# A change to a kernel

A Trainium2 kernel in raw Bass. Each change is traced through the code before it is run; then its result is given, and at the end why.

## The inputs

From the reference program:

~~~python
D_MODEL = 2048
BATCH = 1
SEQ = 512
DEPTH = 1
N_MIXERS = 3
HEAD_DIM = 64
N_HEADS = D_MODEL // HEAD_DIM
BRANCH = N_HEADS * HEAD_DIM
N_KV_A = N_HEADS // 8
KV_A = N_KV_A * HEAD_DIM
WINDOW = 128
BLOCK = 128
NORM_EPS = 1e-6
NEG = -1e30
A_COLS = BRANCH + 2 * KV_A + BRANCH
B_COLS = 4 * BRANCH
C_COLS = 4 * BRANCH + N_HEADS
DEPTH_2 = 2
MEM_TOKENS = 256
EPS = 1e-6
ROPE_THETA = 10000.0
Q_BLOCK = 128
MLA_HEADS = D_MODEL // 256
QK_NOPE_DIM = 128
QK_ROPE_DIM = 64
QK_HEAD_DIM = QK_NOPE_DIM + QK_ROPE_DIM
V_HEAD_DIM = 128
Q_LORA_RANK = D_MODEL // 4
KV_LORA_RANK = D_MODEL // 8
MLA_WIDTH = MLA_HEADS * V_HEAD_DIM
CONV_WIDTH = D_MODEL // 4
CONV_K = 3
MEM_HEADS = 4
MEM_HEAD_DIM = D_MODEL // 16
MEM_WIDTH = MEM_HEADS * MEM_HEAD_DIM
MIX_WIDTH = MLA_WIDTH + CONV_WIDTH + MEM_WIDTH
IN_SPLITS = (Q_LORA_RANK, KV_LORA_RANK, QK_ROPE_DIM, CONV_WIDTH, CONV_WIDTH, CONV_WIDTH, MEM_WIDTH, MIX_WIDTH)
_drawn_inputs = setup_inputs
def setup_inputs(seed=0):
    out = dict(first_inputs(seed))
    for name, value in second_inputs(seed + 1).items():
        if name != "x":
            out[name + "_2"] = value
    return out
def setup_inputs(seed=0):
    import zlib
    import numpy as np
    out = dict(_drawn_inputs(seed))
    spreads = {}
    factors = {'q_norm_g_2': 8.0, 'kv_norm_g_2': 8.0, 'mem_norm_g_2': 8.0, 'post_norm_g_2': 3.068}
    for name, (base, spread) in spreads.items():
        noise = np.random.default_rng([zlib.crc32(name.encode()), seed]).standard_normal(out[name].shape)
        drawn = base * np.exp(spread * noise) if base else spread * noise
        out[name] = __import__('jax').numpy.asarray(drawn.astype(out[name].dtype))
    for name, factor in factors.items():
        out[name] = (out[name] * factor).astype(out[name].dtype)
    return out
~~~

## The kernel

This version passes the check below. Parts that the changes do not touch are left out, as marked.

~~~python
def build(nc, xT, memT, mem, pos, gains, gain_row, sinks, consts, window, w1, w2, out):
    from contextlib import ExitStack
    import numpy as np
    import concourse.bass as bass
    from concourse import mybir
    F32, F32R, I32 = mybir.dt.float32, mybir.dt.float32r, mybir.dt.int32
    ACT = mybir.ActivationFunctionType
    ALU = mybir.AluOpType
    AX = mybir.AxisListType
    P = 128
    D, S, MEM = 2048, 512, 256
    KT, TB, MB = D // P, S // P, MEM // P
# ... lines 13 to 18 left out
    LAYERS, MLA, MH, CT = 2, 8, 4, 4
    WO, MEMORY, QL, KVL, KPE, CONV, QM, HEAD = 0, 16, 25, 29, 31, 32, 44, 48
    N2 = HEAD + 3 * MLA
    KEYS, VALUES, MVT = (1, 3, 5, 7), (8, 0, 2, 4, 6), (4, 3, 3, 3, 3)
# ... lines 23 to 30 left out
    VALUES_AT, WEIGHTS_AT = (4, 9), (14, 12)
# ... lines 32 to 34 left out
    IDENT, ONES, SLOPE, FREQ, PHASE, SIGN, C_COLS = 0, 128, 256, 288, 289, 290, 291
# ... lines 36 to 42 left out
    def chunk1(p, i=0):
        new = isinstance(i, int) and i == 0 and p < 2
        return Chunk(i * 2 + p, p % 2, i + p // 2, i + p // 2, None if new else 2)
    def chunk2(l, p, i=0, stride=0):
        slot = p % 2
        memory = p // N2 + (p % N2 >= QL)
# ... lines 49 to 57 left out
    POSTN, PREN, QN, KVN = 2, 3, 4, 5
# ... lines 59 to 64 left out
    ODD = KT // 2
# ... lines 66 to 73 left out
    def sq_no(l, which):
        return l * SQ_LAYER + (0, KT, 2 * KT, 2 * KT + QRT, SQ_LAYER)[which - 2]
    def loads_of(l, w):
        slot = w % XR
        return slot, l * len(range(slot, ODD, XR)) + (w // XR + 1)
# ... lines 79 to 83 left out
    with ctx:
# ... lines 85 to 93 left out
        h_hi, h_lo = sb("h_hi", KT * S, F32R), sb("h_lo", KT * S, F32R)
# ... lines 95 to 102 left out
        cst, ones_r = sb("cst", C_COLS), sb("ones_r", P, F32R, at=c0 + 4 * ONES)
# ... lines 104 to 107 left out
        zt, posi = sb("zt", S, at=zt0), sb("posi", S, I32, at=zt0)
# ... lines 109 to 118 left out
        post_row = (cs, zt, dg, sqacc)
# ... lines 120 to 122 left out
        memrow1 = sb("memrow1", D, at=m1 + 2048)
        memrow0, sqx = sb("memrow0", D, at=a0 + 8192), sb("sqx", 4 * S, at=a0)
        kt = sb("kt", 2 * S, at=a0)
        x_rows, x_piece = sb("x_rows", TB * D, at=m0), [sb(f"x_piece{n}", 4 * S, at=a0 + 8192 * n) for n in range(2)]
# ... lines 127 to 139 left out
        mv, mk = sb("mv", MB * 512, at=a0 + 8192), sb("mk", MH * MEM, at=a0 + 12288)
        mv_lo, mk_lo = sb("mv_lo", MB * 512, F32R, at=a0 + 8192), sb("mk_lo", MH * MEM, F32R, at=a0 + 12288)
        mk_hi, mv_hi, ptm_lo = (sb(n, 2 * S, F32R, at=g0 + (MLA + 2 * i) * 4 * S)
                                for i, n in enumerate(("mk_hi", "mv_hi", "ptm_lo")))
        ptm_hi = sb("ptm_hi", MB * S, F32R, at=a0 + 4096)
# ... lines 145 to 150 left out
        ident, ones = cst[:, IDENT:IDENT + P], cst[:, ONES:ONES + P]
        ms, r, nt, half = st[:, 0:4], st[:, 4:8], st[:, 8:12], st[:, 12:16]
        mx, nm, ls, es, rl = (st[:, 16 + 8 * i:24 + 8 * i] for i in range(5))
        ss, r_rows = st[:, 56:58], st[:, 58:62]
# ... lines 155 to 157 left out
        ov = [ctx.enter_context(nc.psum_tensor(f"ov{s}", [P, 512], F32)) for s in range(2)]
        sc = ctx.enter_context(nc.psum_tensor("sc", [P, 2048], F32))
        def bank(b, n=512, off=0):
            return sc[:, 512 * b + off:512 * b + off + n]
        def tile(t, n=S):
            return slice(t * n, (t + 1) * n) if isinstance(t, int) else bass.ds(t * n, n)
        last_sums = [[bank(b) for b in range(TB)], (acc[0][:, :], ov[1][:, :], acc[1][:, :], ov[0][:, :])]
# ... lines 165 to 168 left out
        def row_part(b, n):
            return slice(b * D + n * 512, b * D + (n + 1) * 512)
# ... lines 171 to 177 left out
        def sem(name):
            return ctx.enter_context(nc.semaphore(name))
        loaded = [sem("loaded0"), sem("loaded1")]
        consts_in, pos_in, gains_in, window_in = (sem(f"{n}_in") for n in ("consts", "pos", "gains", "window"))
        x_in = [sem(f"x_in{c}") for c in range(len(X_PARTS))]
        first_in = [[sem(f"first_in{s}{n}") for n in range(2)] for s in range(2)]
        hi_first, lo_first = ([sem(f"{n}0"), sem(f"{n}1")] for n in ("hi_first", "lo_first"))
        memrows_in, memory_in, residual_in = sem("memrows_in"), sem("memory_in"), [sem(f"residual_in{n}") for n in range(XR)]
        x_last_in = [sem(f"x_last_in{c}") for c in range(4)]
        x_stored, stored_first, stored, out_stored = (sem(f"{n}_stored") for n in ("x", "residual_first", "residual", "out"))
        waited = sem("waited")
        hi_done, lo_done, chunk_done, hi_half = sem("hi_done"), sem("lo_done"), sem("chunk_done"), sem("hi_half")
        evacuated = [sem("evacuated0"), sem("evacuated1")]
        squared, added, sums_done, ms_done, rs_done = (
            sem(n) for n in ("squared", "added", "sums_done", "ms_done", "rs_done"))
        x_squared, x_added = sem("x_squared"), sem("x_added")
        diag_done, r_done, norm_link, half_set = (sem(n) for n in ("diag_done", "r_done", "norm_link", "half_set"))
        h_hi_done, h_even, h_odd, h_done = (sem(n) for n in ("h_hi_done", "h_even", "h_odd", "h_done"))
        y_hi_done, y_done, h_half_read = sem("y_hi_done"), sem("y_done"), sem("h_half_read")
        mem_ss, r_mem_done = sem("mem_ss"), sem("r_mem_done")
        m_normed, m_hi_done, m_done, mk_in = (sem(n) for n in ("m_normed", "m_hi_done", "m_done", "mk_in"))
        scaled, x_new = sem("scaled"), sem("x_new")
        row_done, row_squared, row_scaled, row_link, row_ready = (
            sem(n) for n in ("row_done", "row_squared", "row_scaled", "row_link", "row_ready"))
# ... lines 202 to 207 stand in the diff
        turned1, pt1_out, pt1_in, values1, tanh1, y1 = (
            sem(n) for n in ("turned1", "pt1_out", "pt1_in", "values1", "tanh1", "y1"))
        lat_normed, lat_hi_done, lat_done = sem("lat_normed"), sem("lat_hi_done"), sem("lat_done")
        mkv_hi_done, mkv_lo_done, qm_hi_done, ptm_hi_done = (sem(n) for n in ("mkv_hi_done", "mkv_lo_done", "qm_hi_done", "ptm_hi_done"))
        kr_link, kr_hi_done, conv_link, u_pad = (sem(n) for n in ("kr_link", "kr_hi_done", "conv_link", "u_pad"))
        scores_m, soft_m_link, shift_m, exp_m, probs_m, turned_m, ptm_done, values_m, om_done = (
            sem(n) for n in ("scores_m", "soft_m_link", "shift_m", "exp_m", "probs_m", "turned_m", "ptm_done", "values_m", "om_done"))
        qk_hi_done, rot_link, qr_hi_done, qk_done, v_done = (sem(n) for n in ("qk_hi_done", "rot_link", "qr_hi_done", "qk_done", "v_done"))
        v_first_lo, v_second_hi, v_second_lo = sem("v_first_lo"), sem("v_second_hi"), sem("v_second_lo")
        scores2, soft2_link, shift2, exp2 = (sem(n) for n in ("scores2", "soft2_link", "shift2", "exp2"))
        turned2, pt2_out, pt2_in, pt2_hi, pt2_lo, values2, tanh2, gate_b, y_a, y_b = (
            sem(n) for n in ("turned2", "pt2_out", "pt2_in", "pt2_hi", "pt2_lo", "values2", "tanh2", "gate_b", "y_a", "y_b"))
# ... lines 220 to 222 left out
        def _(sp):
# ... lines 224 to 244 left out
            sp.dma_start(cst[:, :], consts).then_inc(consts_in, 16)
            load(chunk1(2), w1[:, 2, :])
            load(chunk1(3), w1[:, 3, :])
# ... lines 248 to 270 left out
            def load1(j, i):
                load(chunk1(j, i), w1[:, bass.ds(i * 2 + j, 1), :])
            for i in (2, 3):
                for j in range(2):
                    load(chunk1(j, i), w1[:, i * 2 + j, :])
# ... lines 276 to 325 left out
            for n in range(2 * TB):
                part = tile(n, D // 2)
# ... lines 328 to 331 left out
        def _(pool):
# ... lines 333 to 356 left out
            pool.wait_ge(lo_done, chunk1(PAIR1).n + 1)
# ... lines 358 to 408 left out
        def _(pe):
# ... lines 410 to 413 left out
            def passes(to, w_hi, w_lo, x_hi, x_lo, first, last, w_moves=False):
                for n, (a, b) in enumerate(((w_hi, x_hi), (w_hi, x_lo), (w_lo, x_hi))):
                    a, b = (b, a) if w_moves else (a, b)
                    ins = pe.matmul(to, a, b, start=first and n == 0, stop=last and n == 2)
                return ins
            def k_tile(c, k, x_hi, x_lo, first, last):
                w, x = tile(k, P), tile(k)
                return passes(acc[c.slot][:, :], hi[c.slot][:, w], lo[c.slot][:, w], x_hi[:, x], x_lo[:, x], first, last)
# ... lines 422 to 433 left out
            def features(c, x_hi, x_lo, meanwhile=(), last_reader=False):
                begin(c)
                for k in range(KT):
                    for pause, other in meanwhile:
# ... lines 438 to 443 left out
            def features_first():
                c, d, lag = chunk1(0), chunk1(1), 4
# ... lines 446 to 451 left out
                for k in range(KT + lag):
                    if k < KT:
                        wait_piece(c, k)
                        pe.wait_ge((h_even, h_odd)[k % 2], k // 2 + 1)
                        ins = k_tile(c, k, h_hi, h_lo, k == 0, k == KT - 1)
                        if k == KT - 1:
                            ins.then_inc(chunk_done, 1)
                    if k >= lag:
                        wait_piece(d, k - lag)
                        ins = k_tile(d, k - lag, h_hi, h_lo, k == lag, k == KT + lag - 1)
                ins.then_inc(chunk_done, 1)
            def features_behind_x(c, d, before):
                ahead, behind = KT // 2, 3
                begin(c)
                for k in range(ahead):
                    pe.wait_ge(h_done, before + (k + 1))
                    k_tile(c, k, h_hi, h_lo, k == 0, False)
                begin(d)
                for k in range(ahead - behind):
                    k_tile(d, k, h_hi, h_lo, k == 0, False)
                for k in range(ahead, KT):
                    pe.wait_ge(h_done, before + (k + 1))
                    ins = k_tile(c, k, h_hi, h_lo, False, k == KT - 1)
                    if k == KT - 1:
                        ins.then_inc(chunk_done, 1)
                    k_tile(d, k - behind, h_hi, h_lo, False, False)
                for k in range(KT - behind, KT):
                    ins = k_tile(d, k, h_hi, h_lo, False, k == KT - 1)
                ins.then_inc(chunk_done, 1)
            def rows(c, at, tiles, to, x_hi, x_lo, n, meanwhile=()):
                pe.wait_ge(lo_done, c.n + 1)
                cols = CW // tiles
                for b in range(n // P):
                    for pause, other in meanwhile:
                        if b == pause:
                            other()
                    for j in range(tiles):
                        w, x = tile(j, cols), slice((at + j) * n + b * P, (at + j) * n + (b + 1) * P)
                        ins = passes(to(b), hi[c.slot][:, w], lo[c.slot][:, w], x_hi[:, x], x_lo[:, x],
                                     at + j == 0, at + j == KT - 1, True)
                ins.then_inc(chunk_done, 1)
            def rows_low_last(c, tiles, to, x_hi, x_lo, n, meanwhile):
                pe.wait_ge(hi_done, c.n + 1)
                cols = CW // tiles
                for low_ in range(2):
                    if low_:
                        pe.wait_ge(lo_done, c.n + 1)
                    for b in range(n // P):
                        for pause, other in meanwhile:
# ... lines 501 to 505 left out
                                ins = pe.matmul(to(b), x_hi[:, x], lo[c.slot][:, w], start=False, stop=False)
                            else:
                                pe.matmul(to(b), x_hi[:, x], hi[c.slot][:, w], start=j == 0, stop=False)
                                pe.matmul(to(b), x_lo[:, x], hi[c.slot][:, w], start=False, stop=False)
                ins.then_inc(chunk_done, 1)
            def sums(count_on, squares, of=sqacc, one=ones_r[:, 0:1].bitcast(F32)):
                pe.wait_ge(count_on, squares)
                for b in range(TB):
                    ins = pe.matmul(ov[0][:, b:b + 1], of[:, tile(b, P)], one, start=True, stop=True)
# ... lines 515 to 521 stand in the diff
                pe.wait_ge(diag_done, no + 1)
# ... lines 523 to 534 stand in the diff
                for b in range(TB):
                    for par in range(2):
                        to = bank(2 * par + b // 2, 256, b % 2 * 256)
                        q, k = tile(par * TB + b, P), slice(b * P, b * P + 256)
                        pe.matmul(to, q1[:, q], k_hi[:, k], start=True, stop=False)
                        ins = pe.matmul(to, q1[:, q], k_lo[:, k], start=False, stop=True)
                ins.then_inc(scores1, 1)
            def values_first(i):
                pe.wait_ge(pt1_in, i * (QUADS * 16) + QUADS * 16)
                pe.wait_ge(vcur_done, i * 2 + 2)
                pe.wait_ge(y1, i + 1)
                for kb in range(TB):
                    at, n = 2 * kb * BLK, (2 if kb < TB - 1 else 1) * BLK
                    for par, rows_ in enumerate(HALVES):
                        to = ov[par][rows_, kb * P:kb * P + QUADS * n].rearrange("p (b a i) -> p a b i", a=QUADS, i=BLK)
# ... lines 550 to 554 left out
            def pair(i, first):
                features(chunk1(PAIR1, i), h_hi, h_lo,
                         meanwhile=[(9, lambda: spread(1, ov[1][:, 0:MEM], MEM, zt))] if first else [])
                features(chunk1(PAIR1 + 1, i), h_hi, h_lo,
                         meanwhile=[(6, lambda: scores_first(i))] if first else
# ... lines 560 to 563 left out
            features(q_a, h_hi, h_lo)
            features(q_b, h_hi, h_lo, meanwhile=[(6, lambda: scores_first(A)), (10, lambda: values_first(A - 1))])
            features(z_a, h_hi, h_lo, meanwhile=[(10, lambda: scores_first(B))])
            features(z_b, h_hi, h_lo, meanwhile=[(3, lambda: values_first(A))], last_reader=True)
            def high(c, k, first):
                pe.matmul(acc[c.slot][:, :], hi[c.slot][:, tile(k, P)], h_hi[:, tile(k)], start=first, stop=False)
                pe.matmul(acc[c.slot][:, :], hi[c.slot][:, tile(k, P)], h_lo[:, tile(k)], start=False, stop=False)
            def low(c, k, last):
                return pe.matmul(acc[c.slot][:, :], lo[c.slot][:, tile(k, P)], h_hi[:, tile(k)], start=False, stop=last)
            def features_behind_y(l, p, before, last_values, values_at):
                c, d, lag, more = chunk2(l, p), chunk2(l, p + 1), KT // 2, 3
                begin(c)
                for k in range(KT - 1):
                    if k == values_at:
                        last_values()
                    pe.wait_ge(y_done, before + (k + 1))
                    k_tile(c, k, h_hi, h_lo, k == 0, False)
# ... lines 581 to 588 left out
                k_tile(c, KT - 1, h_hi, h_lo, False, True).then_inc(chunk_done, 1)
# ... lines 590 to 595 left out
            def out_product(l):
                with pe.Fori(1, KT // 2) as i:
                    for p in range(2):
                        features(chunk2(l, WO + p, i, 2), h_hi, h_lo)
            features_behind_y(0, WO, 0, lambda: values_first(B), 11)
            for l in range(LAYERS):
                out_product(l)
                def memory_keys(c, to, pause=0, meanwhile=None):
                    ch = chunk2(l, MEMORY + KEYS[c])
                    pe.wait_ge(lo_done, ch.n + 1)
                    for k in range(KT):
                        if k == pause and meanwhile is not None:
                            meanwhile()
# ... lines 609 to 611 left out
                def memory_values(c):
                    ch = chunk2(l, MEMORY + VALUES[c])
                    first, last = VALUES[c] == min(VALUES), VALUES[c] == max(VALUES)
                    pe.wait_ge(lo_done, ch.n + 1)
                    for b in range(MB):
                        for j in range(MVT[c]):
                            k = sum(MVT[:c]) + j
                            w, x = tile(j), slice(k * MEM + b * P, k * MEM + (b + 1) * P)
                            ins = passes(bank(2 + b), hi[ch.slot][:, w], lo[ch.slot][:, w], m_hi[:, x], m_lo[:, x],
                                         first and j == 0, last and j == MVT[c] - 1, True)
                    ins.then_inc(chunk_done, 1)
                pe.wait_ge(m_done, l * ODD + ODD)
                memory_values(1)
                sums(added, sq_no(l, PREN) + 2)
                memory_keys(0, ov[1][:, 0:MEM], 12, lambda: spread_parts(norm_no(l, POSTN), bank(0)))
                memory_values(2)
                memory_keys(1, ov[1][:, MEM:2 * MEM])
                memory_values(3)
                memory_keys(2, bank(1, MEM))
                memory_values(4)
                memory_keys(3, bank(1, MEM, MEM))
                memory_values(0)
                features_behind_x(chunk2(l, QL), chunk2(l, QL + 1), l * KT)
                features_low_last(chunk2(l, QL + 2), h_hi, h_lo)
                features(chunk2(l, QL + 3), h_hi, h_lo, meanwhile=[(12, lambda: sums(added, sq_no(l, QN) + 2))])
                def spread_prenorm():
                    pe.wait_ge(mk_in, l * 2 + 2)
                    spread_parts(norm_no(l, PREN), bank(1))
                features(chunk2(l, KVL), h_hi, h_lo, meanwhile=[(8, spread_prenorm)])
                sums(added, sq_no(l, KVN) + 2, qacc)
                features(chunk2(l, KVL + 1), h_hi, h_lo)
                spread_parts(norm_no(l, QN), bank(0))
                features(chunk2(l, KPE), h_hi, h_lo)
                sums(added, sq_no(l, KVN) + (KVRT + 2), qacc)
                with pe.Fori(0, CT // 2) as i:
                    for j in range(6):
                        features(chunk2(l, CONV + j, i, 6), h_hi, h_lo)
                spread_parts(norm_no(l, KVN), bank(1), dg_kv_lo)
                def scores_mem(c):
# ... lines 651 to 653 left out
                    for b in range(TB):
                        q, k = tile(b, P), tile(c, MEM)
                        ins = passes(bank(b, MEM), qm_hi[:, q], qm_lo[:, q], mk_hi[:, k], mk_lo[:, k], True, True)
                    ins.then_inc(scores_m, 1)
                def turn_mem(c):
                    pe.wait_ge(probs_m, l * MH + (c + 1))
                    for b in range(TB):
                        for k in range(MB):
                            ins = pe.transpose(bank(b, P, k * P), prob_m[:, b * MEM + k * P:b * MEM + (k + 1) * P], ident)
                    ins.then_inc(turned_m, 1)
                def values_mem(c):
                    pe.wait_ge(ptm_done, l * MH + (c + 1))
                    pe.wait_ge(om_done, l * MH + (c + 1))
                    pe.wait_ge(mkv_lo_done, l * 2 + 2)
                    for k in range(MB):
                        w = slice(k * 512 + c * P, k * 512 + (c + 1) * P)
                        ins = passes(ov[0][:, :], mv_hi[:, w], mv_lo[:, w], ptm_hi[:, tile(k)], ptm_lo[:, tile(k)],
                                     k == 0, k == MB - 1)
                    ins.then_inc(values_m, 1)
                features(chunk2(l, QM), h_hi, h_lo)
                for c in range(1, MH):
                    features(chunk2(l, QM + c), h_hi, h_lo,
                             meanwhile=[(3, lambda: scores_mem(c - 1)), (12, lambda: turn_mem(c - 1))])
                    values_mem(c - 1)
                scores_mem(MH - 1)
                def product(c, to, at, x, first, last, w_moves=False):
                    w = slice(at, at + (2 * P if w_moves else P))
                    return passes(to, hi[c.slot][:, w], lo[c.slot][:, w], m_hi[:, x], l_lo[:, x], first, last, w_moves)
                def project(c, j):
# ... lines 683 to 685 left out
                    for k in range(KVRT):
                        ins = product(c, ov[1][:, :], UK[j] + k * P, tile(k), k == 0, k == KVRT - 1)
                    return ins
                def project_pair(c):
                    for k in range(QRT):
                        product(c, bank(0), k * QW[0] + P, tile(KVRT + k), k == 0, k == QRT - 1)
                    for b in range(TB):
                        for k in range(KVRT):
                            ins = product(c, bank(1 + b // 2, 2 * P, b % 2 * 2 * P), UV + k * 2 * P,
                                          slice(k * S + b * P, k * S + (b + 1) * P), k == 0, k == KVRT - 1, True)
                    return ins
                def scores_head(no, i, j):
                    pe.wait_ge(v_done, l * (MLA // 2) + (i + 1))
                    pe.wait_ge(qk_done, no)
                    for b in range(TB):
                        q = tile(b, P)
                        passes(bank(b), qn_hi[:, q], qn_lo[:, q], kn_hi[:, :], kn_lo[:, :], True, False)
                        pe.matmul(bank(b), qr[:, q], kr_hi[:, :], start=False, stop=False)
                        pe.matmul(bank(b), qr[:, q], kr_lo[:, :], start=False, stop=True).then_inc(scores2, 1)
                def values_head(no, i, j):
                    pe.wait_ge((v_first_lo, v_second_lo)[j], l * (MLA // 2) + (i + 1))
                    pe.wait_ge(y_a, no)
                    to = ov[0][:, :].rearrange("p (h b a i) -> p a h b i", h=2, b=2, a=QUADS)
                    for k in range(TB):
                        if k % 2 == 0:
                            pe.wait_ge(pt2_lo, (no - 1) * 2 + (k // 2 + 1))
# ... lines 712 to 718 stand in the diff
                        pe.wait_ge(ptm_done, l * MH + MH)
                        values_mem(MH - 1)
                        project_pair(hc).then_inc(chunk_done, 1)
                    ins = project(hc, j)
                    if j == 0 and not first:
                        pe.wait_ge(exp2, (no - 1) * TB)
# ... lines 725 to 739 stand in the diff
                head(MLA // 2 - 1, 0)
                head(MLA // 2 - 1, 1, last=True)
                if l + 1 < LAYERS:
                    features_behind_y(l, N2 + WO, l * KT + KT, lambda: values_head(l * MLA + MLA, MLA // 2 - 1, 1), 14)
            def row_products(cg, kg, b):
                c = chunk2(LAYERS, cg * 4 + kg)
                for j in range(4):
                    k = kg * 4 + j
# ... lines 748 to 750 left out
                    ins = passes(last_at(cg, b), hi[c.slot][:, w], lo[c.slot][:, w], h_hi[:, x], h_lo[:, x],
# ... lines 752 to 793 left out
        def _(act):
            def split(c, width=CW):
# ... lines 796 to 798 left out
                act.activation(hi[c.slot][:, 0:width], raw[c.slot][:, 0:width], ACT.Copy).then_inc(hi_done, 1)
            def split_halves(c):
                act.wait_ge(loaded[c.slot], (c.uses + 1) * 16)
                act.wait_ge(chunk_done, c.n + (1 - c.back))
                for n in range(2):
                    part = tile(n, CW // 2)
                    act.activation(hi[c.slot][:, part], raw[c.slot][:, part], ACT.Copy).then_inc((hi_half, hi_done)[n], 1)
# ... lines 806 to 810 left out
            def y_hi_tile(t):
                act.activation(h_hi[:, tile(t)], g[:, tile(t)], ACT.Copy).then_inc(y_hi_done, 1)
            act.wait_ge(gains_in, 16)
            act.activation(r_rows[:, 0:1], gn[:, 0:1], ACT.Copy)
            def split_first(s, n):
                act.wait_ge((first_in[s] + loaded[s:s + 1])[n], 16)
                act.activation(hi[s][:, FIRST[n]], raw[s][:, FIRST[n]], ACT.Copy)\
                    .then_inc(hi_first[s] if n < 2 else hi_done, 1)
            def x_squares(*pairs):
                for w in pairs:
                    if w >= 2:
                        act.wait_ge(x_added, w - 1)
                    act.activation(sqx[:, tile(w % 2, 2 * S)], g[:, tile(w, 2 * S)], ACT.Square).then_inc(x_squared, 1)
            def x_hi(part):
                act.wait_ge(x_in[X_PARTS.index(part)], 16)
                for t in range(part.start, part.stop):
                    act.activation(h_hi[:, tile(t)], g[:, tile(t)], ACT.Copy, scale=gn[:, col(PRE1 + t)]).then_inc(h_hi_done, 1)
            split_first(0, 0)
            x_hi(X_PARTS[0])
            x_hi(X_PARTS[1])
            split_first(1, 0)
            split_first(0, 1)
            x_hi(X_PARTS[2])
            split_first(1, 1)
            split_first(0, 2)
            x_hi(X_PARTS[3])
            split_first(1, 2)
            x_hi(X_PARTS[4])
# ... lines 839 to 844 stand in the diff
                ins = act.activation(rows_[:, :], rows_[:, :], ACT.Square, accum_out=ss[:, b:b + 1])
            ins.then_inc(mem_ss, 1)
            act.wait_ge(mem_ss, 1)
            split(chunk1(PAIR1))
            for c in range(2):
                act.wait_ge(evacuated[chunk1(c).slot], 2)
                for j in range(2):
                    for half_ in range(2):
                        ins = act.activation(k_hi_all[HALVES[half_], tile(2 * c + j)], kt[HALVES[j], tile(c)], ACT.Copy)
                ins.then_inc(k_hi_in, 1)
            multiplied(chunk1(3))
            for b in range(TB):
                ins = act.activation(vall[:, tile(b, 256)], bank(b, 256), ACT.Copy, scale=r_rows[:, b:b + 1])
            ins.then_inc(v_in, 1)
            def q_hi(i, qc):
                act.wait_ge(evacuated[qc.slot], qc.accs + 1)
                act.wait_ge(scores1, i + 1)
                for par, half_ in enumerate(HALVES):
                    ins = act.activation(q1[half_, tile(par)], qt[half_, :], ACT.Copy)
# ... lines 864 to 871 left out
            def tanh_first(i, zc, first=False):
                act.wait_ge(evacuated[zc.slot], zc.accs + 1)
                if not first:
                    act.wait_ge(sg_done, i)
                act.activation(tz, zt[:, :], ACT.Tanh, scale=0.5).then_inc(tanh1, 1)
            def pair(i, first):
                qc, zc = chunk1(PAIR1, i), chunk1(PAIR1 + 1, i)
                split(zc)
                q_hi(i, qc)
                split(chunk1(PAIR1 + 2, i))
                exps_first(i)
# ... lines 883 to 889 stand in the diff
            split(q_b)
            q_hi(A, q_a)
            split(z_a)
            exps_first(A)
            split(z_b)
            q_hi(B, q_b)
            exps_first(B)
            split(wo_first)
            def early_y_hi_tiles(gates, tiles=EARLY):
# ... lines 899 to 918 left out
            def output_tile(l, t, slot, c, nxt, width=CW):
# ... lines 920 to 923 left out
                act.activation(g[:, tile(t)], acc[c.slot][:, :], ACT.Copy).then_inc(evacuated[c.slot], 1)
            def m_hi_pair(l, w):
                act.wait_ge(m_normed, l * KT + (w * 2 + 2))
                act.activation(m_hi[:, tile(w)], area[:, tile(w)], ACT.Copy).then_inc(m_hi_done, 1)
            def output(l):
# ... lines 929 to 935 left out
                m_hi_pair(l, ODD - 1)
# ... lines 937 to 941 left out
            for l in range(LAYERS):
                output(l)
                split_halves(chunk2(l, MEMORY + 1))
                act.wait_ge(m_done, l * ODD + ODD)
# ... lines 946 to 948 left out
                for t in range(KT):
# ... lines 950 to 958 left out
                    act.activation(h_hi[:, tile(t)], g[:, tile(t)], ACT.Copy, scale=gn[:, col(l * GN + (GL + PRE + t))])\
                        .then_inc(h_hi_done, 1)
                    if t % 2 == 1:
# ... lines 962 to 964 left out
                        if w + XR < ODD:
# ... lines 966 to 971 left out
                def latent(p, t):
                    c = chunk2(l, p)
                    multiplied(c)
                    act.activation(g[:, tile(t)], acc[c.slot][:, :], ACT.Copy).then_inc(evacuated[c.slot], 1)
                def latent_square(t, which, j):
                    c = chunk2(l, QL + j) if which == QN else chunk2(l, KVL + j)
                    act.wait_ge(evacuated[c.slot], c.accs + 1)
                    square(g[:, tile(t)], sq_no(l, which) + j, j % 2)
                def memory_keys(half_, src):
                    act.activation(mk[:, tile(half_)], src, ACT.Copy).then_inc(mk_in, 1)
# ... lines 982 to 987 left out
                memory_keys(0, ov[1][:, :])
                memory_keys(1, bank(1))
                act.activation(mv[:, :], sc[:, 1024:2048], ACT.Copy)
# ... lines 991 to 998 left out
                act.wait_ge(r_done, norm_no(l, PREN) + 1)
                act.activation(r_h, bank(1), ACT.Copy).then_inc(r_x_in, 1)
# ... lines 1001 to 1005 left out
                def latent_hi(t, slot, count):
                    act.wait_ge(lat_normed, count)
                    act.activation(m_hi[:, tile(t)], htmp[:, tile(slot)], ACT.Copy).then_inc(lat_hi_done, 1)
# ... lines 1009 to 1012 left out
                for n in range(2):
                    ins = act.activation(kr_hi[64 * n:64 * n + 64, :], rot[0:64, :], ACT.Copy)
# ... lines 1015 to 1022 left out
                def turned_mem(c):
                    act.wait_ge(turned_m, l * MH + (c + 1))
                    for b in range(TB):
                        act.activation(ptm_hi[:, :].rearrange("p (k q) -> p k q", k=MB)[:, :, tile(b, P)],
                                       bank(b, MEM).rearrange("p (k q) -> p k q", k=MB), ACT.Copy).then_inc(ptm_hi_done, 1)
                for raw_, hi_ in ((mk, mk_hi), (mv, mv_hi)):
                    act.activation(hi_[:, :], raw_[:, :], ACT.Copy).then_inc(mkv_hi_done, 1)
                for c in range(MH):
# ... lines 1031 to 1035 left out
                    act.activation(qm_hi[:, :], acc[ch.slot][:, :], ACT.Copy).then_inc(qm_hi_done, 1)
                    if c == MH - 1:
                        split(chunk2(l, HEAD + 1))
                    act.wait_ge(shift_m, l * MH + (c + 1))
                    for b in range(TB):
                        ins = act.activation(prob_m[:, tile(b, MEM)], bank(b, MEM), ACT.Exp, scale=r_scale[:, b:b + 1],
                                             bias=nm[:, b:b + 1], accum_out=ls[:, b:b + 1])
                    ins.then_inc(exp_m, 1)
                def pt_high(no):
                    act.wait_ge(pt2_in, no * (QUADS * 16))
                    for n in range(2):
                        act.activation(keys_half(pt_hi, n), keys_half(pt2, n), ACT.Copy).then_inc(pt2_hi, 1)
                def head(i, j, first=False, last=False):
                    no = l * MLA + (i * 2 + (j + 1))
                    hc, ga, gb = (chunk2(l, HEAD + 3 * j + n, i, 6) for n in range(3))
                    def rotated():
                        if j == 0:
                            act.wait_ge(rot_link, l * MLA + (i * 2 + 2))
                        act.activation(qr[HALVES[j], :], rot[HALVES[j], :], ACT.Copy).then_inc(qr_hi_done, 1)
                    if first:
                        turned_mem(MH - 1)
# ... lines 1057 to 1063 left out
                    act.activation(kn_hi[:, :], ov[1][:, :], ACT.Copy)
                    act.activation(qn_hi[:, :], acc[hc.slot][:, :], ACT.Copy).then_inc(qk_hi_done, 1)
                    if j == 0:
                        if first:
                            act.wait_ge(values_m, l * MH + MH)
                        both = sc[:, 512:512 + TB * 256].rearrange("p (k j d) -> p k j d", k=TB, j=2)
                        for to, n in ((v_hi, 0), (v_raw[0], 0), (v_raw[1], 1)):
                            ins = act.activation(to[:, :].rearrange("p (k d) -> p k d", k=TB), both[:, :, n, :], ACT.Copy)
                        ins.then_inc(v_done, 1)
                    else:
                        act.activation(v_hi[:, :], v_raw[1][:, :], ACT.Copy).then_inc(v_second_hi, 1)
                    if first:
# ... lines 1076 to 1079 left out
                    for b in range(TB):
                        act.wait_ge(shift2, (no - 1) * TB + (b + 1))
                        act.activation(prob2[:, tile(b)], bank(b), ACT.Exp, scale=MLA_SCALE,
                                       bias=nm[:, b:b + 1], accum_out=ls[:, b:b + 1]).then_inc(exp2, 1)
                    if last:
# ... lines 1085 to 1095 left out
                head(0, 0, first=True)
                head(0, 1)
                with act.Fori(1, MLA // 2 - 1) as i:
                    head(i, 0)
                    head(i, 1)
                head(MLA // 2 - 1, 0)
                head(MLA // 2 - 1, 1, last=True)
# ... lines 1103 to 1125 left out
        def _(dve):
# ... lines 1127 to 1139 left out
            class Links:
                def __init__(self, sem_, start):
                    self.sem, self.start, self.n = sem_, start, 0
                def then(self, ins):
                    self.n += 1
                    ins.then_inc(self.sem, 1)
                    dve.wait_ge(self.sem, self.start + self.n)
# ... lines 1147 to 1152 left out
            def diagonal(n=TB, diag=dg):
                for b in range(n):
                    ins = dve.tensor_scalar(diag[:, tile(b, P)], ident, r[:, b:b + 1], None, ALU.mult)
                ins.then_inc(diag_done, 1)
            def diagonals(link, low_=dg_lo):
                link.then(dve.tensor_copy(r_hi[:, :], r))
                link.then(dve.tensor_tensor(nt, r, r_hi[:, :].bitcast(F32), ALU.subtract))
                for diag, part in ((dg_hi, r_hi[:, :].bitcast(F32)), (low_, nt)):
                    for b in range(TB):
                        ins = dve.tensor_scalar(diag[:, tile(b, P)], ident, part[:, b:b + 1], None, ALU.mult)
                ins.then_inc(diag_done, 1)
# ... lines 1164 to 1170 stand in the diff
            def token_norm(no, link, count, features_):
                dve.wait_ge(sums_done, count)
                norm(no, link, features_, ov[0][:, 0:TB])
            def latent_norm(no, link, count, features_):
                dve.wait_ge(sums_done, count)
                link.then(dve.tensor_tensor(nt, ov[0][:, 0:TB], r_sq, ALU.mult))
                dve.tensor_scalar(ms, nt, 1.0 / features_, EPS, ALU.mult, ALU.add).then_inc(ms_done, 1)
                newton(no, link)
# ... lines 1179 to 1185 stand in the diff
                dve.sem_inc(m, 1)
            dve.wait_ge(gains_in, 16)
            def split_first(s, n):
                if n < 2:
                    dve.wait_ge(hi_first[s], n + 1)
                else:
                    dve.wait_ge(hi_done, s + 1)
                part = FIRST[n]
                dve.tensor_tensor(lo[s][:, part], raw[s][:, part], hi[s][:, part].bitcast(F32),
                                  ALU.subtract).then_inc(lo_first[s] if n < 2 else lo_done, 1)
            def x_lo(part):
                for t in range(part.start, part.stop):
                    dve.wait_ge(h_hi_done, t + 1)
                    dve.scalar_tensor_tensor(h_lo[:, tile(t)], g[:, tile(t)], gn[:, col(PRE1 + t)], h_hi[:, tile(t)].bitcast(F32),
                                             ALU.mult, ALU.subtract).then_inc((h_even, h_odd)[t % 2], 1)
            def add_x_squares(pairs):
                for w in pairs:
                    dve.wait_ge(x_squared, w + 1)
                    if w > 1:
                        dve.wait_ge(x_added, w)
                    a = sqx[:, 0:2 * S] if w == 1 else sq[:, :]
                    dve.tensor_tensor(sq[:, :], a, sqx[:, tile(w % 2, 2 * S)], ALU.add).then_inc(x_added, 2 if w == 1 else 1)
# ... lines 1208 to 1219 left out
            split(chunk1(2))
            add_x_squares((5, 6, 7))
            dve.wait_ge(x_added, ODD)
            dve.tensor_tensor(sqacc[:, :], sq[:, 0:S], sq[:, S:2 * S], ALU.add).then_inc(x_added, 1)
            split(chunk1(3))
            dve.wait_ge(consts_in, 16)
            token_norm(0, Links(norm_link, 0), 1, D)
            dve.tensor_copy(r_rows, r)
            split(chunk1(PAIR1))
            dve.wait_ge(r_done, 1)
            dve.tensor_copy(r_x[:, :], ov[0][:, :]).then_inc(r_x_in, 1)
            dve.wait_ge(r_x_in, 1)
            for c in range(2):
                ch = chunk1(c)
                dve.wait_ge(chunk_done, ch.n + 1)
# ... lines 1235 to 1241 stand in the diff
                    ins = dve.tensor_tensor(k_lo_all[half_, tile(c)], kt[half_, tile(c)],
                                            k_hi_all[half_, tile(2 * c + j)].bitcast(F32), ALU.subtract)
                ins.then_inc(k_lo_in, 1)
            def softmax_front(i):
                dve.wait_ge(scores1, i + 2)
                for par in range(2):
                    link = Links(soft1_link, i * 12 + par * 3)
                    half_, part = tile(par, 1024), tile(par, TB)
                    sink = snk[:, col(i * 2 + par)]
# ... lines 1251 to 1256 left out
            def softmax_back(i, meanwhile=None):
                for par in range(2):
                    link = Links(soft1_link, i * 12 + (6 + par * 3))
# ... lines 1260 to 1271 left out
                    if par == 0 and meanwhile is not None:
                        meanwhile()
            def y_half(i, par):
                rows_ = HALVES[par]
                return dve.scalar_tensor_tensor(g[rows_, tile(i)], ov[par][rows_, :], 0.5, sg[rows_, :], ALU.mult, ALU.mult)
# ... lines 1277 to 1294 left out
            def gate_first(i, zc, meanwhile=None):
                dve.wait_ge(chunk_done, zc.n + 1)
                dve.tensor_tensor(zt[:, :], acc[zc.slot][:, :], r_x[:, :], ALU.mult).then_inc(evacuated[zc.slot], 1)
                if meanwhile is not None:
                    meanwhile()
                dve.wait_ge(tanh1, i + 1)
                dve.scalar_tensor_tensor(sg, tz, 1.0, zt[:, :], ALU.add, ALU.mult).then_inc(sg_done, 1)
            def pair(i, first):
                zc = chunk1(PAIR1 + 1, i)
                split(zc)
                q(i, chunk1(PAIR1, i))
                split(chunk1(PAIR1 + 2, i))
                softmax_front(i)
                if not first:
# ... lines 1309 to 1311 left out
            def y_lo_tile(t, count):
                dve.wait_ge(y_hi_done, count)
                dve.tensor_tensor(h_lo[:, tile(t)], g[:, tile(t)], h_hi[:, tile(t)].bitcast(F32),
# ... lines 1315 to 1353 left out
            def y_lo_tiles(before, nxt, last, split_at=KT, weights_at=KT, weights=None):
                for t in range(AHEAD - 1, KT):
# ... lines 1356 to 1359 left out
                    if t == KT - 1:
                        last()
# ... lines 1362 to 1368 left out
            def m_lo_pair(l, w):
                dve.wait_ge(m_hi_done, l * ODD + (w + 1))
# ... lines 1371 to 1411 left out
            def x_scaled(t, l):
                normed(g[:, tile(t)], g[:, tile(t)], gn[:, col(l * KT + (t + POST))], bank(0)).then_inc(scaled, 1)
            for l in range(LAYERS):
# ... lines 1415 to 1420 left out
                dve.wait_ge(r_done, norm_no(l, POSTN) + 1)
# ... lines 1422 to 1426 left out
                def h_low(t):
                    dve.wait_ge(h_hi_done, l * KT + (KT + t + 1))
                    dve.scalar_tensor_tensor(h_lo[:, tile(t)], g[:, tile(t)], gn[:, col(l * GN + (GL + PRE + t))],
                                             h_hi[:, tile(t)].bitcast(F32), ALU.mult, ALU.subtract).then_inc(h_done, 1)
# ... lines 1431 to 1452 left out
                first = chunk2(l, QL)
                dve.wait_ge(stored_first, (l + 1) * 16 * len(STORE_FIRST))
                dve.wait_ge(chunk_done, first.n + 1)
                dve.tensor_copy(g[:, tile(MLA + KVRT)], acc[first.slot][:, :]).then_inc(evacuated[first.slot], 1)
# ... lines 1457 to 1481 left out
                dve.wait_ge(r_done, norm_no(l, QN) + 1)
# ... lines 1483 to 1527 left out
                dve.wait_ge(r_done, norm_no(l, KVN) + 1)
# ... lines 1529 to 1536 left out
                def ptm_low(c):
                    for b in range(TB):
                        dve.wait_ge(ptm_hi_done, (l * MH + c) * TB + (b + 1))
# ... lines 1540 to 1542 left out
                for c in range(MH):
                    no, ch = l * MH + (c + 1), chunk2(l, QM + c)
                    link = Links(soft_m_link, l * (2 * MH) + 2 * c)
                    def mem_out(c):
                        dve.wait_ge(values_m, l * MH + (c + 1))
                        dve.tensor_copy(g[:, tile(CT + c)], ov[0][:, :]).then_inc(om_done, 1)
# ... lines 1549 to 1571 left out
                def y_head(no, t):
                    dve.wait_ge(values2, no + 1)
                    dve.scalar_tensor_tensor(g[:, tile(t)], ov[0][:, :], 0.5, sg, ALU.mult, ALU.mult).then_inc(y_a, 1)
# ... lines 1575 to 1582 left out
                def head(i, j, first=False, last=False):
# ... lines 1584 to 1621 left out
                    def shift(b):
                        one = slice(b, b + 1)
                        dve.wait_ge(scores2, (no - 1) * TB + (b + 1))
                        link.then(dve.tensor_reduce(mx[:, one], bank(b), AX.X, ALU.max))
                        dve.tensor_scalar(nm[:, one], mx[:, one], -MLA_SCALE, None, ALU.mult).then_inc(shift2, 1)
                    def scale(b):
                        one, pr = slice(b, b + 1), prob2[:, tile(b)]
# ... lines 1629 to 1699 left out
            for b in range(TB):
                no, one = norm_no(LAYERS, POSTN) + b, slice(b, b + 1)
                dve.wait_ge(row_squared, (CG - 1) * TB + b + 1)
                link.then(dve.tensor_reduce(tot[:, one], ssq[:, b * CG:(b + 1) * CG], AX.X, ALU.add))
                dve.tensor_scalar(ms[:, one], tot[:, one], 1.0 / D, EPS, ALU.mult, ALU.add).then_inc(ms_done, 1)
# ... lines 1705 to 1714 left out
def kernel(**inputs):
# ... lines 1716 to 1719 left out
    P, D, S, MEM, KT = 128, 2048, 512, 256, 16
# ... lines 1721 to 1750 left out
        memory = [values[1], keys[0], values[2], keys[1], values[3], keys[2], values[4], keys[3], values[0]]
# ... lines 1752 to 1803 left out
~~~

## The check

Each version is built for the chip and then run in the instruction-level simulator with its race detector on. The run must end, and the outputs must be finite and agree with the reference within bounds. A version can fail by a data race, a semaphore race, a deadlock, NaN or inf, wrong values, a read of memory that it has not written, or a refusal by the build. The simulator fills memory that was never written with NaN and refuses most reads of bytes that still belong to an earlier tile.

## Change 1, to the kernel above

~~~diff
--- before.py
+++ after.py
@@ -202,6 +202,7 @@
         x_turned, post_row_in = sem("x_turned"), sem("post_row_in")
         rope_link, angle_done, sin_done, r_x_in = sem("rope_link"), sem("angle_done"), sem("sin_done"), sem("r_x_in")
         k_hi_in, k_lo_in, q_hi_done, q_split, sg_done = (sem(n) for n in ("k_hi_in", "k_lo_in", "q_hi_done", "q_split", "sg_done"))
+        ones_set = sem("ones_set")
         kcur_pad, kcur_done, vcur_done, v_in = sem("kcur_pad"), sem("kcur_done"), sem("vcur_done"), sem("v_in")
         scores1, soft1_link, shift1, exp1 = (
             sem(n) for n in ("scores1", "soft1_link", "shift1", "exp1"))
@@ -515,7 +516,7 @@
                 ins.then_inc(sums_done, 1)
             def spread(no, to, n=S, diag=dg):
                 pe.wait_ge(diag_done, no + 1)
-                pe.matmul(to, ones, diag[:, 0:n], start=True, stop=True).then_inc(r_done, 1)
+                pe.matmul(to, ones_r[:, :].bitcast(F32), diag[:, 0:n], start=True, stop=True).then_inc(r_done, 1)
             for s in pe_from_one:
                 pe.sem_inc(s, 1)
             def spread_parts(no, to, low_=dg_lo):
@@ -523,12 +524,12 @@
                 pe.matmul(to, ones_r[:, :], dg_hi[:, :], start=True, stop=False)
                 pe.matmul(to, ones_r[:, :], low_[:, :], start=False, stop=True).then_inc(r_done, 1)
             def first_sums():
-                pe.wait_ge(consts_in, 16)
-                sums(x_added, ODD + 1, one=ones[:, 0:1])
+                pe.wait_ge(ones_set, 1)
+                sums(x_added, ODD + 1)
             features_first()
             rows_low_last(chunk1(2), KT // 2, lambda b: bank(b, 256), h_hi, h_lo, S,
                           (((1, 1), first_sums),))
-            rows(chunk1(3), KT // 2, KT // 2, lambda b: bank(b, 256), h_hi, h_lo, S, ((1, lambda: spread(0, ov[0][:, :])),))
+            rows(chunk1(3), KT // 2, KT // 2, lambda b: bank(b, 256), h_hi, h_lo, S, ((2, lambda: spread_parts(0, ov[0][:, :])),))
             def scores_first(i):
                 pe.wait_ge(q_split, i + 1)
                 pe.wait_ge(kcur_done, i * 3 + 3)
@@ -712,7 +713,7 @@
                         high_, low_ = (x[:, :].rearrange("p (a h k b i) -> p k a h b i", a=QUADS, h=2, k=TB, b=2)[:, k] for x in (pt_hi, pt2_low))
                         ins = passes(to, v_hi[:, tile(k, P)], v_lo[j][:, tile(k, P)], high_, low_, k == 0, k == TB - 1)
                     ins.then_inc(values2, 1)
-                def head(i, j, first=False, last=False):
+                def head(i, j, first=False, last=False, first_values=False):
                     no = l * MLA + (i * 2 + (j + 1))
                     hc = chunk2(l, HEAD + 3 * j, i, 6)
                     def end_of_memory():
@@ -725,15 +726,16 @@
                         ins = project_pair(hc)
                     if not first:
                         ins.then_inc(chunk_done, 1)
+                    values_at = VALUES_AT[j] + (2 if first_values else 0)
                     def values_before():
                         values_head(no - 1, i if j == 1 else i - 1, 1 - j)
                     features(chunk2(l, HEAD + 3 * j + 1, i, 6), h_hi, h_lo,
-                             meanwhile=[(2, lambda: turn_mem(MH - 1)), (5, end_of_memory)] if first else [(VALUES_AT[j], values_before)])
+                             meanwhile=[(2, lambda: turn_mem(MH - 1)), (5, end_of_memory)] if first else [(values_at, values_before)])
                     scores_head(no, i, j)
                     features(chunk2(l, HEAD + 3 * j + 2, i, 6), h_hi, h_lo, last_reader=last)
                 head(0, 0, True)
                 pe.wait_ge(om_done, l * MH + (MH + 1))
-                head(0, 1)
+                head(0, 1, first_values=True)
                 with pe.Fori(1, MLA // 2 - 1) as i:
                     head(i, 0)
                     head(i, 1)
@@ -839,6 +841,8 @@
             x_squares(0, 1, 2, 3)
             split(chunk1(2))
             x_squares(4, 5, 6, 7)
+            act.wait_ge(consts_in, 16)
+            act.activation(ones_r[:, :], ones, ACT.Copy).then_inc(ones_set, 1)
             split(chunk1(3))
             act.wait_ge(memrows_in, 32)
             for b, rows_ in enumerate((memrow0, memrow1)):
@@ -883,7 +887,6 @@
                 tanh_first(i, zc, first)
             pair(0, True)
             act.wait_ge(r_done, 2)
-            act.activation(ones_r[:, :], ones, ACT.Copy)
             act.activation(r_mem[:, :], ov[1][:, 0:MEM], ACT.Copy).then_inc(r_mem_done, 1)
             with act.Fori(1, A) as i:
                 pair(i, False)
@@ -1164,7 +1167,7 @@
             def norm(no, link, features_, sums_, n=TB, diag=dg):
                 dve.tensor_scalar(ms[:, 0:n], sums_, 1.0 / features_, EPS, ALU.mult, ALU.add).then_inc(ms_done, 1)
                 newton(no, link, n)
-                if no < 2:
+                if no == 1:
                     diagonal(n, diag)
                 else:
                     diagonals(link)
@@ -1179,7 +1182,7 @@
                 link.then(dve.tensor_tensor(r, r, r_rows, ALU.mult))
                 diagonals(link, dg_lo if no % 4 == QN % 4 else dg_kv_lo)
             def norm_links(l, which):
-                return Links(norm_link, l * 29 + (8, 14, 21, 29)[which - 2])
+                return Links(norm_link, l * 29 + (10, 16, 23, 31)[which - 2])
             def normed(to, src, gain, r_b):
                 return dve.scalar_tensor_tensor(to, src, gain, r_b, ALU.mult, ALU.mult)
             for m in dve_from_one:
@@ -1235,7 +1238,7 @@
                 dve.tensor_tensor(kt[:, tile(c)], acc[ch.slot][:, :], r_x[:, :], ALU.mult)\
                     .then_inc(evacuated[ch.slot], 2)
             dve.wait_ge(mem_ss, 1)
-            norm(1, Links(norm_link, 4), D, ss, MB, zt)
+            norm(1, Links(norm_link, 6), D, ss, MB, zt)
             for c in range(2):
                 dve.wait_ge(k_hi_in, c + 1)
                 for j, half_ in enumerate(HALVES):
~~~

### Trace

1. Hunks in order.
- A new semaphore `ones_set`.
- `spread` takes `ones_r` bitcast to F32 in place of `ones`. Its target stays a caller's PSUM slice, and it increments `r_done`.
- `first_sums` waits `ones_set` in place of `consts_in` and uses the default `one`, which is `ones_r[:, 0:1]`.
- Norm 0's broadcast becomes `spread_parts(0, ov[0])`, placed at b = 2 of `rows(chunk1(3))` instead of b = 1. It reads `dg_hi` and `dg_lo`.
- `head` gains `first_values`. For `head(0, 1)` the values slot moves from k = 9 to k = 11.
- ACT writes `ones_r` after `x_squares(4, 5, 6, 7)`. The old write after `r_done` 2 is removed.
- In DVE `norm`, number 0 now takes `diagonals(link)`. The bases of `norm_link` become 10, 16, 23, 31, and norm 1 starts at 6.

2. Who writes the bytes of `ones_r`? It is `sb("ones_r", P, F32R, at=c0 + 4 * ONES)`, where `cst` starts at c0 and `ones` is `cst[:, 128:256]`. It therefore covers exactly the bytes of `ones`, 512 bytes per partition. The new ACT copy is in place, element for element: source 1.0, destination rounded 1.0, the same value. Before it stands `act.wait_ge(consts_in, 16)`, so the constants DMA has landed completely before the read and the overwrite.

3. Can another engine touch these 128 columns while ACT writes them? The printed readers of `ones` were the PE calls in `spread` and `first_sums`, and both now read `ones_r`. The DVE reads `ident`, columns 0 to 127, in `diagonals`. SLOPE begins at 256. Neither overlaps. The first PE reader is `sums` inside `first_sums`, behind `pe.wait_ge(ones_set, 1)`, and the increment is attached to the ACT copy itself. `spread_parts(0, ...)` and `spread(1, ...)` come later on the PE queue, so the wait covers them. Reads of `cst` in omitted lines cannot be checked.

4. PE no longer waits `consts_in` there. Do the later transposes through `ident` lose their order? ACT waits for 16 on `consts_in` and then increments `ones_set` with the following instruction; PE waits that. The DMA therefore still precedes every later PE read of `cst`.

5. Does the new wait close a cycle? PE reaches `first_sums` at (1, 1) of `rows_low_last(chunk1(2))`, after hi and lo of chunk 2. ACT reaches the copy after `split(chunk1(2))`, which needs `chunk_done` ≥ 2 + 1 − 2 = 1, supplied by `features_first`, and after `x_squares` up to 7, which wait `x_added` up to 6. DVE supplies those with `add_x_squares`, the last of them after its own split of chunk 2. PE is not needed beyond chunk 0 and 1 for any of this. The SP queue issues the `cst` DMA before `load(chunk1(2))`. PE already waited for `x_added` at ODD + 1 = 9, so ACT's squares preceded it in any case. No cycle.

6. Norm 0 now. DVE: `split(chunk1(3))`, then `token_norm(0, ...)` waits `sums_done` 1. Split 3 needs ACT's split 3, which needs `chunk_done` 2 (3 + 1 − 2). Both come from `features_first`, so the DVE split does not depend on chunk 2's product. Sums arrive during chunk 2's low pass. DVE then writes `ms`, runs Newton, then `diagonals`. PE in `rows(chunk1(3))` waits `lo_done` 4, runs b = 0 and 1, then at b = 2 waits `diag_done` 1. DVE reaches that increment with nothing further from PE. No cycle.

7. Are the two broadcast matmuls well formed? `ones_r` F32R against `dg_hi` with start=True, then against `low_` with stop=True, into the full 512 columns of `ov[0]`. The chunk products open at that moment lie in `bank(b, 256)` of `sc`, other banks, so the start clears none of their bits. The sums in `ov[0][:, 0:4]` were read by DVE before `diag_done`. `r_done` is on the second matmul, so DVE's `wait_ge(r_done, 1)` sees the complete sum. hi plus the remainder preserves r.

8. Semaphore counts of `norm_link`. Norm 1 used to start at 4, so Newton gives 4 links. The old POSTN base 8 is norm 1's 4 + 4. POSTN to PREN was 8 to 14, six: Newton plus the two `link.then` calls of `diagonals`. With norm 0 at 6, norm 1 starts at 6 and ends at 10; then 10, 16, 23, 31. All shift by 2, the 29 per layer unchanged: layer 1 POSTN is 39 = 31 + 8 − 0, since 31 is the base of the last norm whose Newton precedes it. Is that last equality right?

9. Step 8's last equality needs correction. `norm_links(1, POSTN)` is 29 + 10 = 39. Layer 0's KVN base is 23 for which = 4 + 0 shift: the list indexed by which − 2 gives POSTN 10, PREN 16, QN 23 − 1... directly: POSTN 10, PREN 16, QN 23, KVN 31. The passing bases give 8, 14, 21, 29 and next layer 37: differences 6, 7, 8, 8. The new ones give 10, 16, 23, 31, 39: differences 6, 7, 8, 8, identical. A uniform shift of 2 matches the two new links exactly, so no wait is early or unreachable.

10. Do `diag_done` and `r_done` change? `diagonals` increments `diag_done` once, as `diagonal` does; `spread_parts` increments `r_done` once. Norm 1 still waits `diag_done` 2 and gives `r_done` 2. Unchanged.

11. Data dependencies on DVE inside `diagonals`: the copy to `r_hi` is linked, then `nt` is linked, and only then are both read as scalars. These waits meet the Vector engine's warning in the Trainium skill (VectorE: DVE Perf Modes) that a same-engine read after write can be stale without one. `r` itself is read after Newton, as `diagonal` also read it.

12. Where are `dg_hi`, `dg_lo` and `r_hi` at this early time? Their allocations are in lines left out, so an overlap with memory rows, x, or a pad written early cannot be tested. Within the visible order, PE finishes reading them before `r_done` 1, and DVE waits that before computing `kt` and norm 1's `zt`; the ACT key copies follow `evacuated`. A shared use with `zt`, `dg` or `sqacc` is therefore ordered: `sqacc` is last read before `sums_done` 1.

13. Is `r_rows` still ready for ACT's value scaling? DVE copies it after `diag_done`. ACT waits `evacuated` at 2 for both key chunks first, and those increments follow the copy on DVE. Closed.

14. Norm 1's `spread(1, ov[1][:, 0:MEM], MEM, zt)` multiplies two F32 operands, 128 × 128 by 128 × 256, within one bank. The in-place overwrite is long past. Removing the old ACT copy leaves `r_done` 2 guarding the `r_mem` copy. Later `spread_parts` readers find `ones_r` already set.

15. `values_at` for `head(0, 1)`: VALUES_AT[1] = 9, plus 2 is 11, below KT = 16, so the call still fires. `values_head(1, 0, 0)` precedes `scores_head` for head 2 as before. Its output `ov[0]` differs from `acc`. Between k = 9 and k = 11 PE waits only inside that callback, so the delay gives no one a new wait. The other heads keep 4 and 9; `values_at` is built before the `features` call reads it.

16. Weighing. No visible fault. The riskiest new access is the in-place write of `ones_r` over `ones`, closed by `act.wait_ge(consts_in, 16)` before it and `pe.wait_ge(ones_set, 1)` after it. The remaining doubt is the unseen placement of `dg_hi` and `dg_lo`. The forecast is a pass.

Verdict before the run: it passes the check (chance of passing: 80 in 100).

### Result

The version passed the check.

## Why change 1 passed

A near version read memory that it had not written, or went out of bounds:

~~~text
RuntimeError: Attempt to read data for sbuf tensor ones_r_62 (id: 19) accessed memory that's potentially conflicting with
  - cst_61 (line 90, 
~~~

From that version to this one:

~~~diff
--- before.py
+++ after.py
@@ -203,4 +203,5 @@
         rope_link, angle_done, sin_done, r_x_in = sem("rope_link"), sem("angle_done"), sem("sin_done"), sem("r_x_in")
         k_hi_in, k_lo_in, q_hi_done, q_split, sg_done = (sem(n) for n in ("k_hi_in", "k_lo_in", "q_hi_done", "q_split", "sg_done"))
+        ones_set = sem("ones_set")
         kcur_pad, kcur_done, vcur_done, v_in = sem("kcur_pad"), sem("kcur_done"), sem("vcur_done"), sem("v_in")
         scores1, soft1_link, shift1, exp1 = (
@@ -516,5 +517,5 @@
             def spread(no, to, n=S, diag=dg):
                 pe.wait_ge(diag_done, no + 1)
-                pe.matmul(to, ones, diag[:, 0:n], start=True, stop=True).then_inc(r_done, 1)
+                pe.matmul(to, ones_r[:, :].bitcast(F32), diag[:, 0:n], start=True, stop=True).then_inc(r_done, 1)
             for s in pe_from_one:
                 pe.sem_inc(s, 1)
@@ -524,6 +525,6 @@
                 pe.matmul(to, ones_r[:, :], low_[:, :], start=False, stop=True).then_inc(r_done, 1)
             def first_sums():
-                pe.wait_ge(consts_in, 16)
-                sums(x_added, ODD + 1, one=ones[:, 0:1])
+                pe.wait_ge(ones_set, 1)
+                sums(x_added, ODD + 1)
             features_first()
             rows_low_last(chunk1(2), KT // 2, lambda b: bank(b, 256), h_hi, h_lo, S,
@@ -841,4 +842,6 @@
             split(chunk1(2))
             x_squares(4, 5, 6, 7)
+            act.wait_ge(consts_in, 16)
+            act.activation(ones_r[:, :], ones, ACT.Copy).then_inc(ones_set, 1)
             split(chunk1(3))
             act.wait_ge(memrows_in, 32)
@@ -885,5 +888,4 @@
             pair(0, True)
             act.wait_ge(r_done, 2)
-            act.activation(ones_r[:, :], ones, ACT.Copy)
             act.activation(r_mem[:, :], ov[1][:, 0:MEM], ACT.Copy).then_inc(r_mem_done, 1)
             with act.Fori(1, A) as i:
~~~

`ones_r` is placed with `at=c0 + 4 * ONES`, on the bytes of `cst[:, 128:256]`, so one set of bytes has two names. By the message, a read through `ones_r` is refused while the bytes still belong to `cst`. This is the checker's ownership rule. In the near version the ACT copy into `ones_r` came only after `act.wait_ge(r_done, 2)`. Likely its `spread_parts(0, ...)`, whose result gives `r_done` 1, was the early reader; the message names the tensors, not the instruction.

Here `act.activation(ones_r[:, :], ones, ACT.Copy).then_inc(ones_set, 1)` follows `act.wait_ge(consts_in, 16)`, and `first_sums` begins with `pe.wait_ge(ones_set, 1)`. Every later PE read of `ones_r` is behind that wait. The early copy also hands the bytes over, so a later read through `ones` could meet the reverse conflict (not run). `spread` now reads `ones_r[:, :].bitcast(F32)` and `first_sums` takes the default `one`. The ACT copy itself is the only printed read of `ones` left.

The old kernel was protected because its early broadcasts read `ones`, and the late copy preceded the first `spread_parts`. The near version's bytes likely already held 1.0 on a chip (not run).

The trace in hindsight. The forecast was right. Steps 2 to 4 decided it: the shared bytes, both printed readers renamed, and `ones_set` before the first PE read. They argue ordering and never state the ownership rule.
Step 5's "PE already waited for `x_added`" holds of the kernel before the change, where `first_sums` had the same wait for 9. In the new code that wait comes after `pe.wait_ge(ones_set, 1)`, and ACT and DVE bring `x_added` to 9 with nothing further from PE.
Step 9: "Layer 0's KVN base is 23 for which = 4" is false; 23 is QN's base, KVN's is 31. Also "Step 8's last equality needs correction" is false: 31 + 8 = 39 = 29 + 10.
Step 12 rested on the unprinted places of `dg_hi` and `dg_lo`; the pass settles that doubt for the simulator only.

To carry over. When a use of an aliased tensor moves earlier, move its first write ahead of that use, behind the earlier accesses to those bytes, and make every later reader of those bytes use the new name until they are written through another name, with a semaphore from the write to the first reader on each engine.
